# A change to a kernel

A Trainium2 kernel in raw Bass. Each change is traced through the code before it is run; then its result is given, and at the end why.

## The inputs

From the reference program:

~~~python
D_MODEL = 1024
BATCH = 1
SEQ = 1024
DEPTH = 1
EPS = 1e-6
CONV_DIM = 512
CONV_WIDTH = 31
NSA_HEADS = 8
NSA_KV_HEADS = 2
HEAD_DIM = 64
NSA_GROUP = NSA_HEADS // NSA_KV_HEADS
NSA_Q_DIM = NSA_HEADS * HEAD_DIM
NSA_KV_DIM = NSA_KV_HEADS * HEAD_DIM
CMP_LEN = 32
CMP_STRIDE = 16
CMP_HIDDEN = 128
SEL_BLOCK = 64
SEL_TOPK = 16
WINDOW = 512
Q_BLOCK = 128
FORCE_SCORE = 1e4
LRU_DIM = 512
LRU_HEADS = 8
LRU_BLOCK = LRU_DIM // LRU_HEADS
LRU_CONV_WIDTH = 4
LRU_C = 8.0
FFN_DIM = ((-(-8 * D_MODEL // 3)) + 255) // 256 * 256
IN_SIZES = [2 * CONV_DIM, NSA_Q_DIM, 6 * NSA_KV_DIM, 3 * NSA_HEADS, LRU_DIM, LRU_DIM]
IN_DIM = sum(IN_SIZES)
IN_SPLITS = [int(v) for v in np.cumsum(IN_SIZES)[:-1]]
N_BRANCH = 3
kernel_name = "hybrid_conv_nsa_rglru_adaln"
~~~

The reference program's inputs, by name, type and shape:

~~~text
x: float32 [1, 1024, 1024]
c: float32 [1, 1024]
w_mod: float32 [1, 1024, 6144]
b_mod: float32 [1, 6144]
norm_mix: float32 [1, 1024]
norm_ffn: float32 [1, 1024]
w_in: float32 [1, 1024, 3352]
conv_w_dw: float32 [1, 31, 512]
conv_b_dw: float32 [1, 512]
conv_ln_g: float32 [1, 512]
conv_ln_b: float32 [1, 512]
conv_w_out: float32 [1, 512, 1024]
nsa_pe_k: float32 [1, 32, 64]
nsa_w_ck1: float32 [1, 2048, 128]
nsa_w_ck2: float32 [1, 128, 64]
nsa_pe_v: float32 [1, 32, 64]
nsa_w_cv1: float32 [1, 2048, 128]
nsa_w_cv2: float32 [1, 128, 64]
nsa_w_out: float32 [1, 512, 1024]
lru_w_conv: float32 [1, 4, 512]
lru_b_conv: float32 [1, 512]
lru_w_a: float32 [1, 8, 64, 64]
lru_b_a: float32 [1, 512]
lru_w_x: float32 [1, 8, 64, 64]
lru_b_x: float32 [1, 512]
lru_lam: float32 [1, 512]
lru_w_out: float32 [1, 512, 1024]
w_merge: float32 [1, 1024, 3072]
b_merge: float32 [1, 3072]
w_out: float32 [1, 1024, 1024]
w_ffn_in: float32 [1, 1024, 5632]
w_ffn_out: float32 [1, 2816, 1024]
final_norm: float32 [1024]
~~~

## The kernel

This version passes the check below. Parts that the changes do not touch are left out, as marked.

~~~python
from contextlib import ExitStack
import numpy as np
import concourse.bass as bass
from concourse import mybir
F32 = mybir.dt.float32
F32R = mybir.dt.float32r
ALU = mybir.AluOpType
ACT = mybir.ActivationFunctionType
AX = mybir.AxisListType
P = 128
S = 1024
D = 1024
KT = D // P
TT = S // P
HW = 512
EPS = 1e-6
CONV = 512
CC = CONV // P
TAPS = 31
LTAPS = 4
HD = 64
HEADS = 8
CMP_LEN, CMP_STRIDE = 32, 16
NCMP = (S - CMP_LEN) // CMP_STRIDE + 1
# ... lines 25 to 38 left out
KC_, VC_, VS_, VW_, GA_ = 0, 1, 2, 3, 4
NUX = 14
FIRST = 11
LOOPED = 4
KB = 1024
def build(nc, t, out):
    ctx = ExitStack()
    with ctx:
# ... lines 47 to 51 left out
        PS = ctx.enter_context(nc.psum_tensor("PS", [P, 8, HW], F32))
        HH = at("HH", [P, KT, S], F32R, 0)
        HL = at("HL", [P, KT, S], F32R, 32)
        CV = at("CV", [P, CC + 1, S], F32, 64)
        UX = at("UX", [P, NUX, S], F32, 84)
        WR = at("WR", [P, KT, P], F32, 158)
        WH = at("WH", [P, 2, KT, P], F32R, 162)
        WL = at("WL", [P, 2, KT, P], F32R, 170)
        X = at("X", [P, TT, D], F32, 84)
        WM = at("WM", [P, 4, 2 * D], F32, 116)
        ACC0 = at("ACC0", [P, 2 * D], F32, 196)
        HT = at("HT", [P, 2, HW], F32, 190)
# ... lines 64 to 66 left out
        ACC = at("ACC", [P, D], F32, 186)
# ... lines 68 to 70 left out
        PET = at("PET", [P, 2, CMP_LEN // 2], F32, 114)
        HID = at("HID", [P, 2, NCMP], F32, 112)
# ... lines 73 to 81 left out
        PB = at("PB", [P, 2, 1728], F32, 178)
        QS = at("QS", [P, S], F32, 191.5)
        OT = at("OT", [P, 2, P], F32, 195.5)
        PT = at("PT", [P, 2, 4, P], F32, 196.5)
# ... lines 86 to 90 left out
        MA = at("MA", [P, 4, S], F32, 132)
        MB = at("MB", [P, 4, S], F32, 178)
        XR = at("XR", [P, S], F32, 152)
        RA = at("RA", [P, S], F32, 194)
        RI = at("RI", [P, S], F32, 198)
        SQ = at("SQ", [P, CC, HW], F32, 116)
# ... lines 97 to 101 left out
        DG = at("DG", [P, KT, P], F32, 124)
# ... lines 103 to 106 left out
        WOH = [at("WOH0", [P, KT, HW], F32R, 84), at("WOH1", [P, KT, HW], F32R, 132)]
        WOL = [at("WOL0", [P, KT, HW], F32R, 100), at("WOL1", [P, KT, HW], F32R, 180)]
        X1 = at("X1", [P, TT, D], F32, 148)
        XN = at("XN", [P, 4, D], F32, 64)
        HT2 = at("HT2", [P, 2, HW], F32, 80)
# ... lines 112 to 124 left out
        IDENT = at("IDENT", [P, P], F32, CO)
        ONES = at("ONES", [P, P], F32, CO + 0.5)
# ... lines 127 to 131 left out
        WAX = at("WAX", [P, 2, P], F32, CO + 2.78125)
# ... lines 133 to 136 left out
        SSQ, RSTD, RTMP = sm(0, 8), sm(8, 8), sm(16, 8)
        GSC, GSH = sm(24, 8), sm(32, 8)
# ... lines 139 to 151 left out
        stack_loaded, stack_t, cols_ready = sem("stack_loaded"), sem("stack_t"), sem("cols_ready")
        x_loaded = [sem(f"x_loaded{i}") for i in range(4)]
        wm_loaded = [sem(f"wm_loaded{i}") for i in range(4)]
        wm_used, acc0_ready, mod0_mm, mod_ready = sem("wm_used"), sem("acc0_ready"), sem("mod0_mm"), sem("mod_ready")
# ... lines 156 to 161 left out
        f1, f2, f3 = FormSems("h1"), FormSems("h2"), FormSems("final")
# ... lines 163 to 166 left out
        r1, r3 = RingSems("in"), RingSems("ffn")
# ... lines 168 to 184 left out
        y_mm, y_used, sum_done, lru_step = sem("y_mm"), sem("y_used"), sem("sum_done"), sem("lru_step")
        dg_ready, gb_mm, gb_ready = sem("dg_ready"), sem("gb_mm"), sem("gb_ready")
        m_hi, m_ready = sem("m_hi"), sem("m_ready")
        wo_loaded = [sem("wo_loaded0"), sem("wo_loaded1")]
        wo_scaled, wo_hi, wo_lo, wo_mm, x1_done = (sem("wo_" + n) for n in ("scaled", "hi", "lo", "mm", "x1"))
        x1_loaded = [sem(f"x1_loaded{i}") for i in range(4)]
        wf_loaded, wf_scaled, wf_hi, wf_lo = (sem("wf_" + n) for n in ("loaded", "scaled", "hi", "lo"))
        f_gate, f_prod, f_hi, f_lo = (sem("f_" + n) for n in ("gate", "prod", "hi", "lo"))
        o_mm, o_added = sem("o_mm"), sem("o_added")
        fn_loaded, rows_ready, out_stored = sem("fn_loaded"), sem("rows_ready"), sem("out_stored")
        def products(pe, bank, w, wl, slot, half, r, a=0, e=3 * KT):
            for n in range(a, e):
                wt, h = ((w, HH), (w, HL), (wl, HH))[n // KT]
                k = n % KT
                last = pe.matmul(PS[:, bank, :], wt[:, slot, k, :], h[:, k, half * HW:(half + 1) * HW],
                                 start=(n == 0), stop=(n == 3 * KT - 1))
            if e == 3 * KT:
                last.then_inc(r.mm, 1)
# ... lines 203 to 212 left out
        STEPS = [(qi, g) for qi in reversed(range(TT)) for g in range(2)]
        NST = len(STEPS)
# ... lines 215 to 219 left out
        GI, TI, OI = [], [], {}
        ng = nt = 0
        for u in range(NST):
# ... lines 223 to 228 left out
        OI[NST - 1] = nt
        nt += 1
        assert ng % 2 == 0 and nt % 2 == 0
        BESIDE = [(1 + u // 3, 8 * (u % 3), 8 * (u % 3) + 8) for u in range(6)] + \
                 [(3 + v // 2, 12 * (v % 2), 12 * (v % 2) + 12) for v in range(8)] + [(7, 0, 6), (7, 6, 12)]
        TAIL = ((12, 18), (18, 24))
# ... lines 235 to 241 stand in the diff
        w_in = t["w_in"][0].rearrange("(k p) n -> p k n", p=P)
        w_mod = t["w_mod"][0].rearrange("(k p) n -> k p n", p=P)
        x_t = t["x"][0].rearrange("(t p) d -> p t d", p=P)
        KV = 2 * CONV + HEADS * HD
        LCOL = KV + 6 * P + 3 * HEADS
        CHUNKS = [(KV, KC_), (KV + P, VC_), (KV + 3 * P, VS_), (KV + 5 * P, VW_), (KV + 6 * P, GA_), (KV + 2 * P, KS_),
# ... lines 248 to 253 stand in the diff
            for name, (a, n) in ROWS.items():
                src = t[name] if name == "c" else t[name][0:1, :]
                sp.dma_start(STK[a:a + n, 0, :], src.rearrange("a (r p) -> (a r) p", p=P)).then_inc(stack_loaded, 16)
            for c in range(CC):
                sp.dma_start(STK[TAPS * c:TAPS * (c + 1), 1, :], t["conv_w_dw"][0, :, c * P:(c + 1) * P]).then_inc(stack_loaded, 16)
                sp.dma_start(STK[LTAPS * c:LTAPS * (c + 1), 2, :], t["lru_w_conv"][0, :, c * P:(c + 1) * P]).then_inc(stack_loaded, 16)
            for i in range(4):
                sp.dma_start(X[:, 2 * i:2 * i + 2, :], x_t[:, 2 * i:2 * i + 2, :]).then_inc(x_loaded[i], 16)
# ... lines 262 to 265 left out
            def load_first(i):
                c0, u = CHUNKS[i]
                if i:
                    sp.wait_ge(r1.lo, i)
                if c0 is None:
                    for g in range(2):
                        a = 2 * CONV + g * 4 * HD + (u - QQ) * HD
# ... lines 273 to 280 stand in the diff
            def load_w1(a):
# ... lines 282 to 289 stand in the diff
                    sp.wait_ge(f1.turned, 16)
                    for a, kv in enumerate("kv"):
                        sp.dma_start(W2[:, a, :], t[f"nsa_w_c{kv}2"][0]).then_inc(w2_loaded, 16)
# ... lines 293 to 296 left out
            with sp.Fori(0, 4) as j:
                for q, c0 in enumerate((0, CONV, LCOL, LCOL + CONV)):
                    sp.wait_ge(r1.lo, LOOPED * j + FIRST + q)
                    sp.dma_start(WR[:], w_in[:, :, bass.ds(j * P + c0, P)]).then_inc(r1.loaded[0], 16)
# ... lines 301 to 303 left out
            def load_gate_chunk(br, c, s_):
                gate(sp, r1.lo, 2 * c + (8 * br + s_ + 27))
                sp.dma_start(WR[:], wm[:, :, bass.ds(c * P + (s_ * 4 * P + (1, 2, 0)[br] * D), P)]).then_inc(r1.loaded[0], 16)
            def load_output_chunk(br, c, s_, first=False):
                if not first:
                    gate(sp, y_mm, 2 * c + (8 * br + s_ - 1))
# ... lines 310 to 319 left out
            def load_wax(c, first=False):
                if first:
# ... lines 322 to 324 left out
                for a, w in enumerate((t["lru_w_a"], t["lru_w_x"])):
# ... lines 326 to 343 left out
            def load_wo(q):
                ks = slice(4 * (q % 2), 4 * (q % 2) + 4)
# ... lines 346 to 383 left out
        def _(pool):
# ... lines 385 to 427 left out
            def lo3(i, slot):
                pool.wait_ge(r3.hi, i + 1)
                pool.tensor_tensor(WL3[:, slot], WR3[:, slot], WH3[:, slot].bitcast(F32), ALU.subtract).then_inc(r3.lo, 1)
            def scale(m):
# ... lines 432 to 436 left out
            scale(0)
            def ffn(m, last):
                for fi in range(2):
                    if not (last and fi):
# ... lines 441 to 443 left out
                    pool.tensor_tensor(FL[:, fi, :], FT[:].rearrange("p a b -> p (a b)"), FH[:, fi, :].bitcast(F32),
                                       ALU.subtract).then_inc(f_lo, 1)
                    if fi == 0:
                        pool.wait_ge(wf_hi, m + 1)
                        pool.tensor_tensor(WFL[:], WFR[:], WFH[:].bitcast(F32), ALU.subtract).then_inc(wf_lo, 1)
                    elif not last:
                        scale(m + 1)
            with pool.Fori(0, FP - 1) as m:
# ... lines 452 to 454 left out
        def _(act):
            def stats(src, f, half, junk, waits):
                for i in range(4 * half, 4 * half + 4):
                    waits(i)
                    if i:
                        act.wait_ge(f.square, i)
                    act.activation(junk[:], src[:, i, :], ACT.Square, accum_out=SSQ[:, i:i + 1]).then_inc(f.square, 1)
                act.wait_ge(f.recip, half + 1)
                act.activation(RSTD[:, 4 * half:4 * half + 4], RTMP[:, 4 * half:4 * half + 4], ACT.Sqrt).then_inc(f.rstd, 1)
            def form(f, half, scale, shift, ht):
                for b in range(8 * half, 8 * half + 8):
                    k = b % KT
                    act.wait_ge(f.turned, b + 1)
                    if b >= 2:
                        act.wait_ge(f.ready, b - 1)
                    act.activation(ht[:, b % 2, :], PS[:, 4 + b % 4, :], ACT.Identity,
# ... lines 471 to 479 stand in the diff
            def put(i, dst, bank, func=ACT.Copy):
                for half in range(2):
# ... lines 482 to 488 stand in the diff
                ch.link(act.activation(CB[:, a:a + 1], PS[:, 7, 0:1], ACT.Copy))
                if a:
# ... lines 491 to 493 left out
            def cross(a):
# ... lines 495 to 497 left out
                for g in range(2):
                    o = 1 - g
# ... lines 500 to 506 stand in the diff
                        act.activation(V[:, 4 * (b % 2):4 * (b % 2) + 4, b // 2, :], PS[:, 4 + b, :].rearrange("p (t f) -> p t f", t=4),
                                       ACT.Copy).then_inc(v_ready, 1)
                    act.wait_ge(vt_turned, 5)
                    logits = PS[:, 4, 0:TT * 3 * HEADS].rearrange("p (a b) -> p a b", b=3)
# ... lines 511 to 516 stand in the diff
                if i == 7:
                    act.wait_ge(cmp2_mm, 1)
                    act.activation(KC[:, 0:NCMP], PS[:, 5, 0:NCMP], ACT.Copy).then_inc(kvc_ready, 1)
# ... lines 520 to 523 left out
            act.activation(VC[0:NCMP, :], PS[0:NCMP, 5, 0:P], ACT.Copy).then_inc(kvc_ready, 1)
            act.wait_ge(r1.out, 2 * FIRST)
            act.wait_ge(const_set, 10)
            act.activation(QS[:], UX[:, QQ, :], ACT.Copy, scale=QSC).then_inc(att_q, 1)
            act.wait_ge(att_q, 1)
            with act.Fori(0, 4) as j:
                def exps(u):
                    qi, g = STEPS[u]
                    b, K, Kw = u % 2, P * (qi + 1), P * (min(qi, WIN // P) + 1)
                    act.wait_ge(att_mx, NST * j + u + 1)
                    for n, (a, e) in enumerate(((0, K), (S, S + Kw), (S + WIN + P, S + WIN + P + NCMP))):
                        act.activation(PB[:, b, a:e], PB[:, b, a:e], ACT.Exp, bias=NM[b][:, n:n + 1], scale=SLOPE[:, g:g + 1],
                                       accum_out=DEN[b][:, n:n + 1]).then_inc(att_ex, 1)
                def evac(u):
                    qi, g = STEPS[u]
                    n = len(tiles(qi))
                    for k in range(NGR[u]):
# ... lines 541 to 544 left out
                        act.activation(PT[:, GI[u][k] % 2, 0:m, :], PS[:, 4 + TI[u][k] % 2, 0:m * P].rearrange("p (a b) -> p a b", b=P),
                                       ACT.Copy).then_inc(att_ev, 1)
                def put_o(u):
                    qi = STEPS[u][0]
                    gate(act, att_tg, nt * j + OI[u] + 1)
                    act.activation(UX[:, bass.ds(j + QQ, 1), qi * P:(qi + 1) * P], PS[:, 4 + OI[u] % 2, 0:P], ACT.Copy).then_inc(att_ev, 1)
                def put_half(h):
# ... lines 552 to 556 left out
                    cols = slice(half * HW, (half + 1) * HW)
                    dst = (CV[:, bass.ds(j + 1, 1), cols], SG[:, half, :], UX[:, bass.ds(j + LX, 1), cols], UX[:, bass.ds(j + LG, 1), cols])[q]
                    gate(act, r1.mm, 8 * j + (2 * FIRST + h + 1))
                    act.activation(dst, PS[:, 7, :], ACT.Sigmoid if q == 1 else ACT.Copy).then_inc(r1.out, 1)
                    if half:
                        hi(None, (FIRST + q) % 2, 64 * j + (16 * (FIRST + q + 3) + EXTRA))
                def next_queries():
                    act.activation(QSC, QSC, ACT.Copy, scale=SLOPES[0] / SLOPES[1]).then_inc(att_qsc, 1)
                    act.wait_ge(att_sc, NST * j + NST)
# ... lines 566 to 599 left out
            def lru(c, first=False):
                sig(0, c, 0, first)
                gate(act, lru_r, c + 1)
                ba, bx = ROWS["lru_b_a"][0], ROWS["lru_b_x"][0]
                act.activation(RA[:], PS[:, 6:8, :], ACT.Sigmoid, bias=COLS[:, bass.ds(c + ba, 1)]).then_inc(lru_rr, 1)
                gate(act, lru_i, c + 1)
                act.activation(RI[:], PS[:, 6:8, :], ACT.Sigmoid, bias=COLS[:, bass.ds(c + bx, 1)]).then_inc(lru_ab, 1)
                x0 = UX[:, bass.ds(c + LX, 1), :]
                act.activation(x0, RA[:], ACT.Tanh, scale=SP8[:, bass.ds(c, 1)]).then_inc(lru_ab, 1)
                gate(act, lru_ab, 3 * c + 2)
                act.activation(RA[:], RA[:], ACT.Exp, scale=NSP8[:, bass.ds(c, 1)]).then_inc(lru_ab, 1)
                lg = UX[:, bass.ds(c + LG, 1), :]
                act.activation(lg, lg, ACT.Gelu_apprx_tanh).then_inc(lru_gelu, 1)
                gate(act, lru_v, c + 1)
                act.activation(x0, x0, ACT.Sqrt).then_inc(lru_sq, 1)
                sig(0, c, 1)
            act.wait_ge(lru_x, 1)
            lru(0, True)
            with act.Fori(1, 4) as c:
                lru(c)
            act.wait_ge(y_lru_ready, CC)
            act.activation(YH[1][:], UX[:, LG:LG + CC, :], ACT.Copy).then_inc(y_hi, 1)
            act.wait_ge(conv_steps, CC * TAPS)
            sig(1, 0, 0)
            for half in range(2):
                cols = slice(half * HW, (half + 1) * HW)
# ... lines 626 to 628 left out
                else:
                    act.wait_ge(y_mm, 8)
# ... lines 631 to 637 left out
            for c in range(CC):
                act.wait_ge(ln_norm, 2)
                act.activation(CV[:, c, :], CV[:, c, :], ACT.Silu, bias=col("conv_ln_b", c),
                               scale=col("conv_ln_g", c)).then_inc(y_conv_ready, 1)
            act.wait_ge(gb_mm, 2)
            act.wait_ge(y_conv_ready, CC)
            act.activation(YH[2][:], CV[:, 0:CC, :], ACT.Copy).then_inc(y_hi, 1)
            with act.Fori(2, 4) as c:
                sig(1, c, 0)
                sig(1, c, 1)
            def wo_hi_part(q):
                act.wait_ge(wo_scaled, q + 1)
                ks = slice(4 * (q % 2), 4 * (q % 2) + 4)
                act.activation(WOH[q // 2][:, ks, :], (WOA, WOR)[q // 2][:, ks, :], ACT.Copy).then_inc(wo_hi, 1)
# ... lines 652 to 654 left out
            wo_hi_part(1)
            with act.Fori(1, 3) as c:
                sig(2, c, 0)
# ... lines 658 to 669 stand in the diff
                act.wait_ge(r3.loaded[slot], loaded)
                if mm is not None:
                    act.wait_ge(r3.mm, mm)
                act.activation(WH3[:, slot], WR3[:, slot], ACT.Copy).then_inc(r3.hi, 1)
            for half in range(2):
                stats(X1, f2, half, JUNK2, lambda i: act.wait_ge(x1_done, TT + i + 1))
                form(f2, half, GSC2, GSH2, HT2)
# ... lines 677 to 679 left out
            def ffn(m, first, last):
                for fi in range(2):
                    for half in range(2):
                        act.wait_ge(r3.mm, 8 * m + 4 * fi + half + 1)
                        if not (first and fi == 0):
                            act.wait_ge(f_prod, 4 * m + 2 * fi - 1 + half)
                        act.activation(SA[:, half, :], PS[:, half, :], ACT.Silu).then_inc(f_gate, 1)
                    if not (last and fi):
                        ffn_hi(0, 32 * m + 16 * fi + 32)
                        ffn_hi(1, 32 * m + 16 * fi + 32, 8 * m + 4 * fi + 4)
                    act.wait_ge(f_prod, 4 * m + 2 * fi + 2)
                    if not first:
                        act.wait_ge(o_mm, 16 * m)
                    act.activation(FH[:, fi, :], FT[:].rearrange("p a b -> p (a b)"), ACT.Copy).then_inc(f_hi, 1)
                    if fi == 0:
                        act.wait_ge(wf_scaled, m + 1)
                        act.activation(WFH[:], WFR[:], ACT.Copy).then_inc(wf_hi, 1)
            ffn(0, True, False)
            with act.Fori(1, FP - 1) as m:
# ... lines 699 to 703 left out
        def _(pe):
# ... lines 705 to 707 left out
            pe.transpose(PS[:, 1, 0:CC * TAPS], STK[0:CC * TAPS, 1, :], IDENT[0:CC * TAPS, 0:CC * TAPS])
            pe.transpose(PS[:, 2, 0:CC * LTAPS], STK[0:CC * LTAPS, 2, :], IDENT[0:CC * LTAPS, 0:CC * LTAPS]).then_inc(stack_t, 1)
            def turn(src, f, half, at0, blocks=range(KT)):
                pe.wait_ge(f.xhat, 4 * half + 4)
                for b in (8 * half + k for k in blocks):
                    k = b % KT
                    if b >= 4:
                        pe.wait_ge(f.plain, b - 3)
# ... lines 716 to 729 stand in the diff
                pe.wait_ge(v_ready, 4)
                if a:
                    pe.wait_ge(kvc_ready, 1)
# ... lines 733 to 739 left out
                for l in range(nl):
                    last = pe.matmul(PS[:, 7, 0:1], W1[:, l, :], PET[:, a, l:l + 1], start=(l == 0), stop=(l == nl - 1))
                last.then_inc(cmp_mm, 1)
            def compress_out(a):
                pe.wait_ge(hid_ready, a + 1)
                for g in range(2):
                    if a == 0:
                        last = pe.matmul(PS[g * HD:(g + 1) * HD, 5, 0:NCMP], W2[:, 0, :], HID[:, g, 0:NCMP], start=True, stop=True)
                    else:
                        last = pe.matmul(PS[0:NCMP, 5, g * HD:(g + 1) * HD], HID[:, g, 0:NCMP], W2[:, 1, :], start=True, stop=True)
                last.then_inc(cmp2_mm, 1)
            for i in range(FIRST):
                pe.wait_ge(r1.lo, i + 1)
# ... lines 753 to 758 stand in the diff
                    pe.wait_ge(mp_used, KT * (m + 1))
                    if m == 3:
                        pe.wait_ge(v_ready, 6)
                    for k in range(KT):
                        last = pe.matmul(PS[:, 4, k:k + 1], ACC[:, k * P:(k + 1) * P], ONES[:, 0:1], start=True, stop=True)
                    last.then_inc(mod_mm, 1)
                if i == 5:
                    pe.wait_ge(r1.out, 10)
                    pe.wait_ge(modc_done, 3)
                    for b in range(4):
                        for k in range(4):
                            tok = 4 * (b % 2) + k
                            last = pe.transpose(PS[:, 4 + b, k * P:(k + 1) * P], UX[:, VS_ + b // 2, tok * P:(tok + 1) * P], IDENT[:])
                        last.then_inc(vt_turned, 1)
                    n = 3 * HEADS
                    pe.wait_ge(v_ready, 1)
                    for tok in range(TT):
                        last = pe.transpose(PS[:, 4, tok * n:(tok + 1) * n], UX[0:n, GA_, tok * P:(tok + 1) * P], IDENT[0:n, 0:n])
                    last.then_inc(vt_turned, 1)
# ... lines 778 to 785 left out
            pe.wait_ge(r1.out, 2 * FIRST)
            pe.wait_ge(modc_done, 4)
            pe.wait_ge(table_made, 7)
            with pe.Fori(0, 4) as j:
                def scores(u):
                    qi, g = STEPS[u]
                    rows = slice(g * HD, (g + 1) * HD)
                    q = QS[rows, qi * P:(qi + 1) * P]
                    K, Kw = P * (qi + 1), P * (min(qi, WIN // P) + 1)
                    if u:
                        pe.wait_ge(att_mx, NST * j + u)
                    for b, (a, e) in enumerate(((0, min(K, HW)), (HW, K))):
                        if e > a:
                            pe.matmul(PS[:, b, 0:e - a], q, UX[rows, KS_, a:e], start=True, stop=True)
                    for b, (a, e) in enumerate(((K - Kw, K - Kw + min(Kw, HW)), (K - Kw + HW, K))):
                        if e > a:
                            pe.matmul(PS[:, 2 + b, 0:e - a], q, UX[rows, KW_, a:e], start=True, stop=True)
                    pe.matmul(PS[:, 3, P:P + NCMP], q, KC[rows, 0:NCMP], start=True, stop=True).then_inc(att_sc, 1)
                def beside(h, a, e):
                    q, half = h // 2, h % 2
                    if a == 0:
                        pe.wait_ge(r1.out, 8 * j + (2 * FIRST + h))
                        pe.wait_ge(r1.lo, LOOPED * j + (FIRST + q + 1))
                    products(pe, 7, WH, WL, (FIRST + q) % 2, half, r1, a, e)
                def turn_p(u, k):
# ... lines 811 to 813 left out
                    for i, (br, kt, a) in enumerate(tiles(qi)[4 * k:4 * k + 4]):
                        m = NCMP if br == 2 else P
                        last = pe.transpose(PS[0:m, 4 + TI[u][k] % 2, i * P:(i + 1) * P], PB[:, u % 2, a:a + m], IDENT[:])
# ... lines 817 to 821 left out
                def pv(u, k):
# ... lines 823 to 827 left out
                    for n in range(4 * k, min(4 * k + 4, len(ts))):
# ... lines 829 to 831 left out
                        last = pe.matmul(PS[:, 6, br * HD:(br + 1) * HD], PT[0:m, GI[u][k] % 2, n - 4 * k, :], v,
# ... lines 833 to 860 left out
            def merge(br, c, s_, between=None, first=False):
# ... lines 862 to 879 left out
                for half in range(2):
                    for n in range(nk):
                        w, y = terms[n // CC]
                        last = pe.matmul(PS[:, 4 + half, :], w[:, s_, n % CC, :], y[:, n % CC, half * HW:(half + 1) * HW],
                                         start=(n == 0), stop=(n == nk - 1))
                last.then_inc(y_mm, 1)
            def lru_products(a, c):
                for half in range(2):
                    last = pe.matmul(PS[:, 6 + half, :], WAX[:, a, :], XR[:, half * HW:(half + 1) * HW], start=True, stop=True)
                last.then_inc((lru_r, lru_i)[a], 1)
            def lru(c, first=False):
                def r_part():
                    pe.wait_ge(wax_loaded, 64 * c + 64)
                    pe.wait_ge(lru_x, c + 1)
                    if not first:
                        pe.wait_ge(lru_ab, 3 * c)
                    lru_products(0, c)
                merge(0, c, 0, r_part, first)
                pe.wait_ge(lru_rr, c + 1)
                lru_products(1, c)
                merge(0, c, 1)
            lru(0, True)
            with pe.Fori(1, 4) as c:
                lru(c)
            def ln_sums():
                pe.wait_ge(lru_ab, 12)
                pe.wait_ge(conv_steps, CC * TAPS)
                for half in range(2):
                    for c in range(CC):
                        last = pe.matmul(PS[:, 6 + half, :], ONES[:], CV[:, c, half * HW:(half + 1) * HW], start=(c == 0), stop=(c == CC - 1))
                    last.then_inc(ln_sum, 1)
            def ln_vars(half):
                pe.wait_ge(ln_sq, half + 1)
                for c in range(CC):
                    last = pe.matmul(PS[:, 6 + half, :], ONES[:], SQ[:, c, :], start=(c == 0), stop=(c == CC - 1))
                last.then_inc(ln_var, 1)
# ... lines 916 to 920 left out
            def spread(n):
# ... lines 922 to 925 left out
                for b in range(2):
                    last = pe.matmul(PS[:, 6 + b, :], ONES[:], DG[:, 4 * b:4 * b + 4, :].rearrange("p a b -> p (a b)"), start=True, stop=True)
                last.then_inc(gb_mm, 1)
            for n in range(2):
                merge(1, 1, n, lambda: spread(n))
            with pe.Fori(2, 4) as c:
                merge(1, c, 0)
                merge(1, c, 1)
# ... lines 934 to 960 stand in the diff
                pe.wait_ge(wf_lo, m + 1)
                for tok in range(TT):
                    rows = slice(tok * P, (tok + 1) * P)
                    for nh in range(2):
                        i = 2 * tok + nh
# ... lines 966 to 968 left out
                        for h, w in ((FH, WFH), (FH, WFL), (FL, WFH)):
                            for fi in range(2):
                                last = pe.matmul(PS[:, 4 + i % 4, :], h[:, fi, rows], w[:, fi, nh * HW:(nh + 1) * HW],
                                                 start=(n == 0), stop=(n == 5))
                                n += 1
                        last.then_inc(o_mm, 1)
            def ffn(m, first):
# ... lines 976 to 984 stand in the diff
            ffn(0, True)
            with pe.Fori(1, FP) as m:
# ... lines 987 to 989 left out
        def _(dve):
# ... lines 991 to 994 left out
            dve.tensor_copy(CW[:], PS[:, 1, 0:CC * TAPS].rearrange("p (c t) -> p c t", c=CC))
            link(dve.tensor_copy(LCW[:], PS[:, 2, 0:CC * LTAPS].rearrange("p (c t) -> p c t", c=CC)))
            dve.sem_inc(cols_ready, 1)
            ccol = col("c", 0, 8)
            def mod0(k):
                dve.wait_ge(wm_loaded[k % 4], 16 * (k // 4 + 1))
                if k == 0:
                    ins = dve.tensor_scalar(ACC0[:], WM[:, 0, :], ccol[:, 0:1], None, ALU.mult)
                else:
                    dve.wait_ge(wm_used, k)
                    ins = dve.scalar_tensor_tensor(ACC0[:], WM[:, k % 4, :], ccol[:, k:k + 1], ACC0[:], ALU.mult, ALU.add)
                ins.then_inc(wm_used, 1)
            def rstd(f, half):
                a = slice(4 * half, 4 * half + 4)
                dve.wait_ge(f.square, 4 * half + 4)
# ... lines 1010 to 1017 stand in the diff
                    dve.tensor_copy(HH[:, k, cols], ht[:, b % 2, :]).then_inc(f.hi, 1)
# ... lines 1019 to 1029 stand in the diff
            dve.sem_inc(acc0_ready, 1)
            dve.wait_ge(mod0_mm, 1)
            link(dve.tensor_tensor(MODC[:, 0:16], PS[:, 3, 0:16], col("b_mod", 0, 16), ALU.add))
            dve.tensor_copy(GSH, MODC[:, 0:8]).then_inc(mod_ready, 1)
            dve.scalar_tensor_tensor(GSC, MODC[:, 8:16], 1.0, col("norm_mix", 0, 8), ALU.add, ALU.mult).then_inc(mod_ready, 1)
            split(f1, 0, HT)
            split(f1, 1, HT)
# ... lines 1037 to 1050 left out
            def stage(a):
                nl = CMP_LEN // 2
                dve.wait_ge(r1.out, 2 * a + 2)
# ... lines 1054 to 1056 left out
                for g in range(2):
                    rows = slice(g * HD, (g + 1) * HD)
                    src = UX[rows, KC_ + a, :].rearrange("p (c l o) -> p o l c", o=2, l=nl // 2)
                    for o, dst in ((g, ST2[rows, g]), (1 - g, ST[rows])):
                        for h in range(2):
                            ls = slice(h * nl // 2, (h + 1) * nl // 2)
# ... lines 1063 to 1078 left out
            def tap(c, shift, first=False):
                w = CW[:, bass.ds(c, 1), TAPS - 1 - shift].rearrange("p a -> p a")
                res, src = CV[:, bass.ds(c, 1), shift:S], CV[:, bass.ds(c + 1, 1), 0:S - shift]
                if not first:
                    dve.wait_ge(conv_steps, TAPS * c + shift)
                if shift == 0:
                    ins = dve.tensor_scalar(res, src, w, COLS[:, bass.ds(c + ROWS["conv_b_dw"][0], 1)], ALU.mult, ALU.add)
                else:
                    ins = dve.scalar_tensor_tensor(res, src, w, res, ALU.mult, ALU.add)
                ins.then_inc(conv_steps, 1)
            def pair(j, first):
                ch = Chain(dve, att_step, LINKS * j)
                def maxima(u):
# ... lines 1092 to 1095 left out
                    gate(dve, att_sc, NST * j + u + 1)
                    flat = PS[:].rearrange("p b n -> p (b n)")
                    for n, (o, s_, bias) in enumerate((
# ... lines 1099 to 1104 left out
                def outputs(u):
                    qi, g = STEPS[u]
                    r = RR[u % 2]
                    dve.wait_ge(att_ex, 3 * NST * j + 3 * u + 3)
# ... lines 1109 to 1119 left out
                def glu():
                    for half in range(2):
                        v = CV[:, bass.ds(j + 1, 1), half * HW:(half + 1) * HW]
                        dve.wait_ge(r1.out, 8 * j + (2 * FIRST + 3 + half))
# ... lines 1124 to 1126 left out
                for u in range(NST):
                    if u < NST - 1:
                        maxima(u + 1)
                    if u <= GLU_AT and not first:
                        for shift in range(*FAR_AT[u]):
                            tap(j - 1, shift)
# ... lines 1133 to 1139 stand in the diff
                ch.link(dve.tensor_scalar(SLOPE, SLOPE, SLOPES[1] / SLOPES[0], None, ALU.mult))
                ch.link(dve.tensor_scalar(NSLOPE, NSLOPE, SLOPES[1] / SLOPES[0], None, ALU.mult))
                assert ch.n == LINKS
            pair(0, True)
            with dve.Fori(1, 4) as j:
# ... lines 1145 to 1159 left out
            def add_branch(br, c, s_):
                e = 2 * c + (8 * br + s_)
                for half in range(2):
                    cols = slice(half * HW, (half + 1) * HW)
                    dst = (MA, MB)[s_][:, bass.ds(c, 1), cols]
                    ps = PS[:, 4 + half:5 + half, :]
                    dve.wait_ge(r1.out, 2 * e + (54 + half + 1))
                    dve.wait_ge(y_mm, e + 1)
                    if br == 0:
                        dve.tensor_tensor(dst, gm(br, half).unsqueeze(1), ps, ALU.mult).then_inc(y_used, 1)
                    else:
                        dve.tensor_tensor(YT[:].unsqueeze(1), gm(br, half).unsqueeze(1), ps, ALU.mult).then_inc(y_used, 1)
                        dve.wait_ge(y_used, 2 * e + half + 1)
                        ins = dve.tensor_tensor(dst, dst, YT[:].unsqueeze(1), ALU.add)
# ... lines 1174 to 1180 stand in the diff
                lb = ROWS["lru_b_conv"][0]
                def w(n):
                    return LCW[:, bass.ds(c, 1), n].rearrange("p a -> p a")
                ch.link(dve.tensor_scalar(xr, x0, w(3), COLS[:, bass.ds(c + lb, 1)], ALU.mult, ALU.add))
                for sh in range(1, LTAPS):
                    ins = dve.scalar_tensor_tensor(xr[:, :, sh:S], x0[:, :, 0:S - sh], w(3 - sh), xr[:, :, sh:S], ALU.mult, ALU.add)
                    if sh < LTAPS - 1:
                        ch.link(ins)
                    else:
                        ins.then_inc(lru_x, 1)
                        dve.wait_ge(lru_x, c + 1)
                add_branch(0, c, 0)
                dve.wait_ge(lru_ab, 3 * c + 3)
                ch.link(dve.tensor_tensor(RI[:], RI[:], XR[:], ALU.mult))
                ch.link(dve.tensor_tensor(XR[:], RA[:], RA[:], ALU.mult))
                dve.scalar_tensor_tensor(x0, xr, 1.0, x0, ALU.add, ALU.mult).then_inc(lru_v, 1)
                dve.wait_ge(lru_sq, c + 1)
                ch.link(dve.tensor_tensor(ri, ri, x0, ALU.mult))
                ch.link(dve.tensor_tensor_scan(XR[:], RA[:], RI[:], 0.0, ALU.mult, ALU.add))
                lg = UX[:, bass.ds(c + LG, 1), :]
# ... lines 1201 to 1217 stand in the diff
            for half in range(2):
                cols = slice(half * HW, (half + 1) * HW)
                dve.wait_ge(ln_sum, half + 1)
                dve.scalar_tensor_tensor(CV[:, 0:CC, cols], over_c(PS[:, 6 + half, :]), -1.0 / CONV, CV[:, 0:CC, cols],
                                         ALU.mult, ALU.add).then_inc(ln_cent, 1)
            add_branch(1, 0, 0)
            add_branch(1, 0, 1)
# ... lines 1225 to 1228 left out
            for half in range(2):
                cols = slice(half * HW, (half + 1) * HW)
# ... lines 1231 to 1243 left out
            add_branch(1, 1, 0)
            spread_rows(1)
            add_branch(1, 1, 1)
            dve.wait_ge(y_hi, 2)
            dve.tensor_tensor(YL[2][:], CV[:, 0:CC, :], YH[2][:].bitcast(F32), ALU.subtract).then_inc(y_lo, 1)
            with dve.Fori(2, 4) as c:
                add_branch(1, c, 0)
                add_branch(1, c, 1)
# ... lines 1252 to 1258 left out
            def lo_wo(q):
                dve.wait_ge(wo_hi, q + 1)
                ks = slice(4 * (q % 2), 4 * (q % 2) + 4)
                dve.tensor_tensor(WOL[q // 2][:, ks, :], (WOA, WOR)[q // 2][:, ks, :], WOH[q // 2][:, ks, :].bitcast(F32),
                                  ALU.subtract).then_inc(wo_lo, 1)
            dve.wait_ge(gb_ready, 1)
            add_branch(2, 0, 0)
            add_branch(2, 0, 1)
            scale_wo(0)
# ... lines 1268 to 1279 stand in the diff
                lo_wo(q)
            def add_out(i):
                tok, cols = i % TT, slice((i // TT) * HW, (i // TT + 1) * HW)
                dve.wait_ge(wo_mm, i + 1)
                dve.wait_ge(x1_loaded[tok // 2], 16)
                dve.tensor_tensor(X1[:, tok, cols], X1[:, tok, cols], PS[:, i % 4, :], ALU.add).then_inc(x1_done, 1)
            def xhat(half):
                rstd(f2, half)
                for i in range(4):
                    if half and i == 0:
                        dve.wait_ge(f2.turned, 8)
                    dve.tensor_scalar(XN[:, i, :], X1[:, 4 * half + i, :], RSTD[:, 4 * half + i:4 * half + i + 1], None,
# ... lines 1292 to 1300 stand in the diff
                for half in range(2):
                    dve.wait_ge(f_gate, 4 * m + 2 * fi + half + 1)
                    dve.wait_ge(r3.mm, 8 * m + 4 * fi + 3 + half)
                    if not (first and fi == 0):
                        dve.wait_ge(f_lo, 2 * m + fi)
                    dve.tensor_tensor(FT[:, half, :], SA[:, half, :], PS[:, 2 + half, :], ALU.mult).then_inc(f_prod, 1)
            def add_ffn(m):
                for i in range(16):
                    tok, cols = i // 2, slice((i % 2) * HW, (i % 2 + 1) * HW)
                    dve.wait_ge(o_mm, 16 * m + i + 1)
                    dve.tensor_tensor(X1[:, tok, cols], X1[:, tok, cols], PS[:, 4 + i % 4, :], ALU.add).then_inc(o_added, 1)
            product(0, 0, True)
            product(0, 1, True)
            with dve.Fori(1, FP) as m:
# ... lines 1315 to 1320 left out
            for i in range(TT):
                if i % 4 == 0:
                    rstd(f3, i // 4)
                dve.scalar_tensor_tensor(X1[:, i, :], X1[:, i, :], RSTD[:, i:i + 1], FNB[:], ALU.mult, ALU.mult).then_inc(rows_ready, 1)
# ... lines 1325 to 1341 left out
~~~

## The check

Each version is built for the chip and then run in the instruction-level simulator with its race detector on. The run must end, and the outputs must be finite and agree with the reference within bounds. A version can fail by a data race, a semaphore race, a deadlock, NaN or inf, wrong values, a read of memory that it has not written, or a refusal by the build. The simulator fills memory that was never written with NaN and refuses most reads of bytes that still belong to an earlier tile. The race detector takes semaphore waits and drains, with what follows from them, as order. Queue order serves between TensorE's matmuls and transposes, except in the row-tile case below; on another engine it does not order a compute instruction's write after an earlier compute instruction's read, whatever the distance. It also counts as data races, when nothing orders them, two engines on one PSUM bank and 32-partition quadrant, reads included; two matmuls from different row tiles of one tiling mode into one bank and quadrant; and two Pool instructions in which different Q7 cores both read or both write the same 16 partitions, the cores being counted from each operand's start partition. A wait on an engine's compute instruction covers its earlier compute instructions. Most reads of SBUF or PSUM bytes last written under another tensor's name are refused, padding included.

## Change 1, to the kernel above

~~~diff
--- before.py
+++ after.py
@@ -235,7 +235,7 @@
         ENDS = {u: h for u, (h, a, e) in enumerate(BESIDE) if e == 3 * KT}
         GLU_AT = 9
         LINKS = 5 * NST + 2 + 2
-        NEAR = 2 * (NST - GLU_AT - 1)
+        NEAR = 3 * (NST - GLU_AT - 1)
         FAR_AT = [(u * (TAPS - NEAR) // (GLU_AT + 1) + NEAR, (u + 1) * (TAPS - NEAR) // (GLU_AT + 1) + NEAR) for u in range(GLU_AT + 1)]
         for h in range(HEADS):
             assert SLOPES[h] == 2.0 ** round(np.log2(SLOPES[h]))
@@ -248,6 +248,7 @@
                   (KV + 4 * P, KW_)] + [(None, QQ + j) for j in range(4)]
         LANDS = [16 * (i + 1) + 16 * max(0, i - 6) for i in range(FIRST)]
         EXTRA = 16 * 4
+        M_ORDER = [k for c in range(4) for k in (c, c + 4)]
         block = ctx.enter_context(nc.Block())
         @block.sync
         def _(sp):
@@ -273,8 +274,8 @@
                         sp.dma_start(WR[:, :, g * HD:(g + 1) * HD], w_in[:, :, a:a + HD]).then_inc(r1.loaded[0], 16)
                 else:
                     sp.dma_start(WR[:], w_in[:, :, c0:c0 + P]).then_inc(r1.loaded[0], 16)
-            def load_mod(m):
-                for k in range(KT):
+            def load_mod(m, h):
+                for k in range(4 * h, 4 * h + 4):
                     if m or k >= 2:
                         sp.wait_ge(mp_used, KT * m + k - 1)
                     sp.dma_start(MP[:, k % 2, :], w_mod[k, :, (m + 2) * D:(m + 3) * D]).then_inc(mp_loaded[k % 2], 16)
@@ -282,8 +283,8 @@
                 sp.dma_start(W1[:], t[f"nsa_w_c{'kv'[a]}1"][0].rearrange("(l p) n -> p l n", p=P)).then_inc(w1_loaded[a], 16)
             for i in range(FIRST):
                 load_first(i)
-                if i % 2 and i < 8:
-                    load_mod(i // 2)
+                if 1 <= i <= 8:
+                    load_mod((i - 1) // 2, (i - 1) % 2)
                 if i == 3:
                     sp.wait_ge(f1.square, TT)
                     load_w1(0)
@@ -471,9 +472,10 @@
                                    bias=shift[:, k:k + 1], scale=scale[:, k:k + 1]).then_inc(f.plain, 1)
             for half in range(2):
                 stats(X, f1, half, JUNK, lambda i: act.wait_ge(x_loaded[i // 2], 16))
-            act.wait_ge(mod_ready, 2)
-            for half in range(2):
-                form(f1, half, GSC, GSH, HT)
+                act.wait_ge(f1.square, 4 * half + 4)
+                act.wait_ge(f1.rstd, half + 1)
+                for i in range(4 * half, 4 * half + 4):
+                    act.activation(X[:, i, :], X[:, i, :], ACT.Copy, scale=RSTD[:, i:i + 1]).then_inc(f1.xhat, 1)
             def hi(i, slot, loaded):
                 act.wait_ge(r1.loaded[0], loaded)
                 act.activation(WH[:, slot], WR[:], ACT.Copy).then_inc(r1.hi, 1)
@@ -482,7 +484,10 @@
                     act.wait_ge(r1.mm, 2 * i + 1 + half)
                     act.activation(dst[:, half * HW:(half + 1) * HW], PS[:, bank + half, :], func).then_inc(r1.out, 1)
             hi(0, 0, LANDS[0])
+            act.wait_ge(mod_ready, 2)
+            form(f1, 0, GSC, GSH, HT)
             hi(1, 1, LANDS[1])
+            form(f1, 1, GSC, GSH, HT)
             ch = Chain(act, act_step)
             def hidden(a):
                 act.wait_ge(cmp_mm, a + 1)
@@ -500,7 +505,8 @@
                     act.dma_start(ST2[o * HD:(o + 1) * HD, g, :, :], ST[g * HD:(g + 1) * HD, :, :]).then_inc(st_crossed, 16)
             for i in range(FIRST):
                 put(i, UX[:, CHUNKS[i][1], :], 2 * (i % 2))
-                hi(i + 2, i % 2, LANDS[i + 2] if i + 2 < FIRST else 16 * (i + 3) + EXTRA)
+                if i != 5:
+                    hi(i + 2, i % 2, LANDS[i + 2] if i + 2 < FIRST else 16 * (i + 3) + EXTRA)
                 if i == 5:
                     for b in range(4):
                         act.wait_ge(vt_turned, b + 1)
@@ -511,6 +517,7 @@
                     gates = GT[:].rearrange("p t (h b) -> p (t h) b", b=3)
                     act.activation(gates[:, :, 0:2], logits[:, :, 1:3], ACT.Sigmoid).then_inc(v_ready, 1)
                     act.activation(gates[:, :, 2:3], logits[:, :, 0:1], ACT.Sigmoid).then_inc(v_ready, 1)
+                    hi(i + 2, i % 2, LANDS[i + 2])
                     cross(0)
                 if i == 6:
                     hidden(0)
@@ -658,12 +665,13 @@
                 sig(2, c, 1)
             for s_ in range(2):
                 sig(2, 3, s_)
-            act.wait_ge(y_mm, 24)
-            act.wait_ge(sum_done, 32)
-            for k in range(KT):
+            act.wait_ge(r1.mm, 102)
+            for k in M_ORDER:
+                act.wait_ge(sum_done, 32 if k == KT - 1 else 18 + 4 * (k % 4) + 2 * (k // 4))
                 m = (MA, MB)[k // 4][:, k % 4, :]
                 act.activation(HH[:, k, :], m, ACT.Copy).then_inc(m_hi, 1)
             act.wait_ge(m_ready, KT)
+            act.wait_ge(y_mm, 24)
             wo_hi_part(2)
             wo_hi_part(3)
             def ffn_hi(slot, loaded, mm=None):
@@ -716,14 +724,13 @@
                     for i in range(4):
                         last = pe.transpose(PS[:, 4 + b % 4, i * P:(i + 1) * P], src[:, at0 + i, k * P:(k + 1) * P], IDENT[:])
                     last.then_inc(f.turned, 1)
+            turn(X, f1, 0, 0, range(4))
             pe.wait_ge(acc0_ready, 1)
             for j in range(16):
                 last = pe.matmul(PS[:, 3, j:j + 1], ACC0[:, j * P:(j + 1) * P], ONES[:, 0:1], start=True, stop=True)
             last.then_inc(mod0_mm, 1)
-            turn(X, f1, 0, 0)
-            turn(X, f1, 1, 4)
-            pe.wait_ge(f1.ready, 16)
-            pe.wait_ge(cols_ready, 1)
+            turn(X, f1, 0, 0, range(4, KT))
+            turn(X, f1, 1, 4, range(4))
             def compress_in(a):
                 nl = CMP_LEN // 2
                 pe.wait_ge(w2_loaded, 16 * 4)
@@ -753,6 +760,15 @@
                 if i >= 2:
                     pe.wait_ge(r1.out, 2 * (i - 1))
                 for half in range(2):
+                    if i == 0:
+                        pe.wait_ge(f1.ready, 8 * half + 8)
+                        if half == 0:
+                            pe.wait_ge(mod_ready, 2)
+                            products(pe, 0, WH, WL, 0, 0, r1, 0, 12)
+                            turn(X, f1, 1, 4, range(4, 6))
+                            products(pe, 0, WH, WL, 0, 0, r1, 12, 24)
+                            turn(X, f1, 1, 4, range(6, KT))
+                            continue
                     products(pe, 2 * (i % 2) + half, WH, WL, i % 2, half, r1)
                 if i % 2 and i < 8:
                     m = i // 2
@@ -934,27 +950,32 @@
             with pe.Fori(0, 4) as c:
                 merge(2, c, 0)
                 merge(2, c, 1)
-            pe.wait_ge(m_ready, KT)
             pe.wait_ge(r1.out, 102)
             pe.wait_ge(gb_ready, 2)
+            def rows_out(nh, tok, k, n):
+                last = None
+                for z, (h, w) in enumerate(((HH, WOH[nh]), (HH, WOL[nh]), (HL, WOH[nh]))):
+                    last = pe.matmul(PS[:, tok % 4, :], h[:, k, tok * P:(tok + 1) * P], w[:, k, :],
+                                     start=(n + z == 0), stop=(n == KT - 1 and z == 2))
+                return last
+            pe.wait_ge(wo_lo, 2)
+            for n, k in enumerate(M_ORDER):
+                pe.wait_ge(m_ready, n + 1)
+                for tok in range(4):
+                    last = rows_out(0, tok, k, n)
+                    if n == KT - 1:
+                        last.then_inc(wo_mm, 1)
             for nh in range(2):
-                pe.wait_ge(wo_lo, 2 * nh + 2)
-                for tok in range(TT):
-                    rows = slice(tok * P, (tok + 1) * P)
+                if nh:
+                    pe.wait_ge(wo_lo, 4)
+                for tok in range(4 * (1 - nh), TT):
                     i = TT * nh + tok
-                    if i >= 4:
-                        pe.wait_ge(x1_done, i - 3)
-                    n = 0
-                    for h, w in ((HH, WOH[nh]), (HH, WOL[nh]), (HL, WOH[nh])):
-                        for k in range(KT):
-                            last = pe.matmul(PS[:, i % 4, :], h[:, k, rows], w[:, k, :], start=(n == 0), stop=(n == 3 * KT - 1))
-                            n += 1
+                    pe.wait_ge(x1_done, i - 3)
+                    for k in range(KT):
+                        last = rows_out(nh, tok, k, k)
                     last.then_inc(wo_mm, 1)
-                    if i == TT + 6:
-                        turn(XN, f2, 0, 0, range(4))
-            turn(XN, f2, 0, 0, range(4, KT))
-            turn(XN, f2, 1, 0)
-            pe.wait_ge(f2.ready, 16)
+                    if i in (TT + 5, TT + 6):
+                        turn(XN, f2, 0, 0, range(4) if i == TT + 5 else range(4, KT))
             pe.wait_ge(x1_done, 16)
             def out_mm(m):
                 pe.wait_ge(f_lo, 2 * m + 2)
@@ -976,9 +997,13 @@
                 for q in range(4):
                     pe.wait_ge(r3.lo, 4 * m + q + 1)
                     if not (first and q < 2):
-                        pe.wait_ge(f_prod, 4 * m + 2 * (q // 2))
+                        pe.wait_ge((f_gate, f_prod)[q % 2], 4 * m + 2 * (q // 2))
                     for half in range(2):
+                        if first and q == 0:
+                            pe.wait_ge(f2.ready, 8 * half + 8)
                         products(pe, 2 * (q % 2) + half, WH3, WL3, q % 2, half, r3)
+                        if first and q == 0 and half == 0:
+                            turn(XN, f2, 1, 0)
                     if q == 1 and not first:
                         out_mm(m - 1)
                         pe.wait_ge(o_added, 16 * m)
@@ -1010,8 +1035,8 @@
                 link(dve.tensor_scalar(RTMP[:, a], SSQ[:, a], 1.0 / D, EPS, ALU.mult, ALU.add))
                 dve.reciprocal(RTMP[:, a], RTMP[:, a]).then_inc(f.recip, 1)
                 dve.wait_ge(f.rstd, half + 1)
-            def split(f, half0, ht):
-                for b in range(8 * half0, 8 * half0 + 8):
+            def split(f, half0, ht, blocks=range(KT)):
+                for b in (8 * half0 + k for k in blocks):
                     half, k = b // KT, b % KT
                     cols = slice(half * HW, (half + 1) * HW)
                     dve.wait_ge(f.plain, b + 1)
@@ -1019,11 +1044,9 @@
                     dve.wait_ge(f.hi, b + 1)
                     dve.tensor_tensor(HL[:, k, cols], ht[:, b % 2, :], HH[:, k, cols].bitcast(F32), ALU.subtract).then_inc(f.ready, 1)
             mod0(0)
-            for i in range(TT):
-                if i % 4 == 0:
-                    mod0(1 + i // 4)
-                    rstd(f1, i // 4)
-                dve.tensor_scalar(X[:, i, :], X[:, i, :], RSTD[:, i:i + 1], None, ALU.mult).then_inc(f1.xhat, 1)
+            for half in range(2):
+                mod0(1 + half)
+                rstd(f1, half)
             for k in range(3, KT):
                 mod0(k)
             dve.wait_ge(wm_used, KT)
@@ -1133,7 +1156,7 @@
                     if u == GLU_AT:
                         glu()
                     if u > GLU_AT:
-                        for shift in range(2 * (u - GLU_AT - 1), 2 * (u - GLU_AT)):
+                        for shift in range(3 * (u - GLU_AT - 1), 3 * (u - GLU_AT)):
                             tap(j, shift, first and shift == 0)
                     outputs(u)
                 dve.wait_ge(conv_steps, TAPS * j + NEAR)
@@ -1174,7 +1197,7 @@
                         ins.then_inc(sum_done, 1)
                         dve.wait_ge(sum_done, 2 * e + (half + 1 - 16))
             N_LRU = 8
-            def lru(c):
+            def lru(c, taps=()):
                 ch = Chain(dve, lru_step, N_LRU * c)
                 x0 = UX[:, bass.ds(c + LX, 1), :]
                 xr, ri, ra = XR[:].unsqueeze(1), RI[:].unsqueeze(1), RA[:].unsqueeze(1)
@@ -1201,17 +1224,17 @@
                 dve.wait_ge(lru_gelu, c + 1)
                 ch.link(dve.tensor_tensor(lg, lg, xr, ALU.mult))
                 dve.sem_inc(y_lru_ready, 1)
+                for shift in taps:
+                    tap(CC - 1, shift)
                 add_branch(0, c, 1)
                 assert ch.n == N_LRU
-            lru(0)
-            for shift in range(NEAR, NEAR + 10):
-                tap(CC - 1, shift)
-            with dve.Fori(1, 4) as c:
+            middle = (NEAR + TAPS) // 2
+            lru(0, range(NEAR, middle))
+            lru(1, range(middle, TAPS))
+            with dve.Fori(2, 4) as c:
                 lru(c)
             dve.wait_ge(y_hi, 1)
             dve.tensor_tensor(YL[1][:], UX[:, LG:LG + CC, :], YH[1][:].bitcast(F32), ALU.subtract).then_inc(y_lo, 1)
-            for shift in range(NEAR + 10, TAPS):
-                tap(CC - 1, shift)
             dve.wait_ge(conv_steps, CC * TAPS)
             def over_c(ap):
                 return ap.unsqueeze(1).to_broadcast([P, CC, HW])
@@ -1268,12 +1291,17 @@
             scale_wo(1)
             lo_wo(0)
             lo_wo(1)
-            with dve.Fori(1, 4) as c:
+            with dve.Fori(1, 3) as c:
                 add_branch(2, c, 0)
                 add_branch(2, c, 1)
-            for k in range(KT):
-                dve.wait_ge(m_hi, k + 1)
-                dve.tensor_tensor(HL[:, k, :], (MA, MB)[k // 4][:, k % 4, :], HH[:, k, :].bitcast(F32), ALU.subtract).then_inc(m_ready, 1)
+            def m_lo(ks):
+                for k in ks:
+                    dve.wait_ge(m_hi, M_ORDER.index(k) + 1)
+                    dve.tensor_tensor(HL[:, k, :], (MA, MB)[k // 4][:, k % 4, :], HH[:, k, :].bitcast(F32), ALU.subtract).then_inc(m_ready, 1)
+            add_branch(2, 3, 0)
+            m_lo(M_ORDER[:4])
+            add_branch(2, 3, 1)
+            m_lo(M_ORDER[4:])
             for q in (2, 3):
                 scale_wo(q)
             for q in (2, 3):
@@ -1292,9 +1320,10 @@
                                       ALU.mult).then_inc(f2.xhat, 1)
             for i in range(2 * TT):
                 add_out(i)
-                if i == TT + 4:
+                if i == TT + 3:
                     xhat(0)
-            split(f2, 0, HT2)
+                if i in (TT + 5, TT + 6):
+                    split(f2, 0, HT2, range(4) if i == TT + 5 else range(4, KT))
             xhat(1)
             split(f2, 1, HT2)
             def product(m, fi, first):
~~~

### Trace

1. Hunks in order.
- `NEAR` goes from 2 to 3 per step; `FAR_AT` follows.
- `M_ORDER` is added.
- `load_mod(m, h)` loads half a chunk at SP trips 1 to 8 (MP, `mp_used`, `mp_loaded`).
- Act scales X in place (`f1.xhat`); `form(f1, …)` is interleaved with `hi(0)` and `hi(1)`.
- `hi(7)` moves after the gate activations.
- Act's HH writes follow `M_ORDER` with partial `sum_done`; `y_mm` 24 moves below them.
- PE's f1 turns (banks 4-7) are split around the first products (bank 0).
- The output product runs k-outer for tok 0-3 (banks 0-3); the f2 turns move.
- PE's ffn takes `f_gate` for even q, and the second f2 turn goes inside the first product.
- DVE loses the f1 scaling; `split` takes blocks; taps move into `lru(0)` and `lru(1)`; `m_lo` is split; `xhat(0)` comes one step earlier.

2. Taps. NST = 16 and GLU_AT = 9, so NEAR = 3·6 = 18. `range(3 * (u - GLU_AT - 1), 3 * (u - GLU_AT))` gives 0-2 at u = 10 and 15-17 at u = 15. `FAR_AT[0]` starts at 18 and `FAR_AT[9]` ends at 13+18 = 31. For c = 3 the remainder is 18..30: middle = 24, `lru(0)` takes 18-23 and `lru(1)` 24-30. The first of these waits `conv_steps` ≥ 93+18 = 111, the count that ends pair 3. Each tap waits for the previous one, and 124 is reached. `lru(1)` as a static call uses chain base 8, and `Fori(2, 4)` continues at 16.

3. Does the split load starve anyone? PE at i = 1 waits `mp_used` 8, so it needs `load_mod(0, 1)`, issued after `load_first(2)`, which waits `r1.lo` 2. PE's own products at i = 1 already need `r1.lo` 2. At i = 3, 5 and 7 the needed half follows `load_first(4)`, `(6)` and `(8)`, that is `r1.lo` 4, 6 and 8, again what those products waited for. Across halves `KT * m + k - 1` leaves the slot rule unchanged. The consumer of MP is among left-out lines, so its place in its queue cannot be checked.

4. `hi(7)` now follows vt_turned 5. PE's five turns at i = 5 need `r1.out` 10, `modc_done` 3 and `v_ready` 1. `modc_done` 3 needs `mp_used` 24, hence SP trip 6 and `r1.lo` 6. None of these needs `hi(7)`. Slot 1 is free, since `put(5)` waited `r1.mm` 12, and LANDS[7] = 128+16 = 144 is the value the generic call passed.

5. Act's X scaling. The Square reads of X[:, i] are followed by a write on the same engine; `act.wait_ge(f1.square, 4 * half + 4)` orders it. RSTD is Act's own output, held by `f1.rstd` half+1. DVE's `rstd` supplies `f.recip` without needing xhat. PE waits xhat 4 or 8. A [P,1] scale is a legal pointer operand for ACTIVATE, as the Trainium skill's ScalarE page states.

6. The f1 cycle. PE turns b = 0-3 with no `plain` wait, then does the ACC0 matmuls. DVE raises `mod_ready` 2. Act has done `hi(0)` and forms b = 0-7; PE's b = 4-7 need plain 1-4, and its b = 8-11 need plain 5-8. Act's `hi(1)` needs SP's `load_first(1)`, which needs `r1.lo` 1, from `hi(0)`. PE at i = 0 needs `r1.lo` 1 and `f1.ready` 8, then n = 0-11. Turns 12 and 13 need plain 9 and 10, from Act's second form; turns 14 and 15 need 11 and 12. DVE's split follows. Nothing circles. SP's `f1.turned` 16 at i = 3 is reached inside i = 0.

7. Could `put(0)` overwrite X before turns 14 and 15 read it, since `r1.mm` 1 comes earlier? UX slot 0 is 84-88 KiB, while those turns read X tiles 4-7 at 100-116. Besides, `put` is after `form(f1, 1)`, which waits `f1.turned` 16. Bank 0 and the removed `cols_ready`: `mod_ready` is a later DVE increment on the same engine and covers it.

8. `sum_done` for e = 16+2c+s ends at 18+4c+2s. The formula gives k = 0: 18, k = 4: 20, k = 6: 28, and k = 7: 32. HH's old readers are PE's `products` calls, 22+32+48 = 102 increments, so `r1.mm` 102 closes the overwrite. HL's writer reaches it through `m_hi`.

9. Does DVE block itself? `m_lo(M_ORDER[:4])` comes before `add_branch(2, 3, 1)` and needs `m_hi` 4, hence sum_done 24 and `r1.mm` 102. That gate product needs `y_used` only up to `add_branch(2, 3, 0)`, which precedes. The second half needs 32 and follows. WOH1 (132-148) lies on MA and WOL1 (180-196) on MB. Act keeps `m_ready` 8 before `wo_hi_part(2)`, and `lo_wo(2)` waits on that.

10. Output product. PE takes `m_ready` n+1 in the same order as DVE writes. Each tok owns a bank, with start at n+z = 0 and stop at n = 7, z = 2, so no start clears another group. wo_mm 1-4 come in order. Then i = 4 waits x1_done 1 and i = 15 waits 12; the bank is tok%4 = i%4.

11. `split(f2, 0, …)` now writes HH and HL while PE still computes i = 14 and 15. The split writes columns 0-511; tok 6 and 7 read 768-1023. The last readers of 0-511 are i = 8-11, and DVE passed wo_mm 12 in `add_out(11)`. Progress: `xhat(0)` needs x1_done 12, given by `add_out(11)`. PE's turns 4-7 need plain 4, hence ready 2, from the split after `add_out(13)`. Banks 4-5 were last read by `add_branch`, before x1_done.

12. ffn. Even q writes banks 0-1, read only by Act's Silu; `f_gate` 4m+2(q//2) counts exactly those reads. Odd q writes banks 2-3, read by DVE, and keeps `f_prod`. Bank 0 at q = 0 follows x1_done 16.

13. Is there a cycle at the second f2 turn? PE now waits `r3.lo` 1 before `turn(XN, f2, 1, 0)`. `lo3(0)` needs `r3.hi` 1, from an `ffn_hi` call. If that call came after `form(f2, 1, …)`, it would wait for that turn and all would stop. The definition ends just above `for half in range(2):`, and the calls lie in the left-out lines straight after `form(f2, half, …)`, which may belong to that loop's body. The printed lines do not decide it. If a call follows half 0, half 0 needs only turns already issued at i = 13 and 14. The remaining order closes: products half 0 on `f2.ready` 8, turn on xhat 8, half 1 on `f2.ready` 16.

14. Weighing: no printed line yields a fault. The riskiest new access is the early split into HH beside the last output products, closed by the disjoint columns and `dve.wait_ge(wo_mm, i + 1)`. The remaining doubt is a deadlock through `r3.lo` in step 13, and less so through the unseen MP consumer. The forecast is a pass, with a hang as the main alternative.

Verdict before the run: it passes the check (chance of passing: 66 in 100).

### Result

The version passed the check.

## Why change 1 passed

A near version deadlocked:

~~~text
DeadlockException: Deadlock detected!
simulate(): machine quiescent with 54 timeline(s) still parked — deadlock:
  core 0 I-176: parked on SemWait { wait: SyncWait { sync_type: semaphore, id: 159, ant_name: Some("mp_used"), wait_mode: sem_ge_imm, wait_value: Some(1), wait_reg: None }, receive_overhead_ns: 0 }
  core 0 I-2318: parked on SemWait { wait: SyncWait { sync_type: semaphore, id: 126, ant_name: Some("h1_plain"), wait_mode: sem_ge_imm, wait_value: Some(9), wait_reg: None }, receive_overhead_ns: 29 }
~~~

From that version to this one:

~~~diff
--- before.py
+++ after.py
@@ -284,6 +284,6 @@
             for i in range(FIRST):
                 load_first(i)
-                if i < 8:
-                    load_mod(i // 2, i % 2)
+                if 1 <= i <= 8:
+                    load_mod((i - 1) // 2, (i - 1) % 2)
                 if i == 3:
                     sp.wait_ge(f1.square, TT)
~~~

The easiest place to break is the SP queue around the first two loads. `form(f1, 1, GSC, GSH, HT)` now stands behind `hi(1, 1, LANDS[1])` on Act, and `hi` waits `r1.loaded[0]` 32, which only `load_first(1)` completes. In the near version SP ran `load_mod(0, 0)` at i = 0. At k = 2 its `sp.wait_ge(mp_used, KT * m + k - 1)` is `mp_used` 1, the wait in the message, so `load_first(1)` was never issued. Act then never reached the second form and `h1_plain` stayed at 8.

The parked wait for 9 fits DVE's `split` at b = 8 or PE's `turn` at b = 12; the message does not say which. The consumer that raises `mp_used` is in left-out lines, likely DVE code after `split(f1, 1, HT)`, which closes the cycle.

`if 1 <= i <= 8:` keeps it right. `load_first(1)` needs only `r1.lo` 1, which follows from `hi(0, 0, LANDS[0])`, before either form. SP may then park on `mp_used` 1 while Act, PE and DVE finish the second half. The rule comes from the code and the message: an in-order queue parked on a wait issues nothing behind it.

On a chip. No chip run of this version is shown, and a pass in the simulator leaves that open.

The trace in hindsight. The forecast was right. Step 6 decided it, with "Act's `hi(1)` needs SP's `load_first(1)`", but it did not ask whether `load_mod(0, 0)` could stand in front of that load. Step 3 tested only the second halves, `load_mod(0, 1)` onward, so the order that the near version broke was never tested by name.

Steps 3 and 4 left the MP consumer unseen, step 9's claim about `y_used` leans on the left-out waits of `merge`, and step 13 left the `ffn_hi` calls open. The pass settles that none of these hangs in the simulator. By step 13's own reasoning it also shows that the first `ffn_hi` call stands before `form(f2, 1, …)` on Act, since that form waits for a turn that PE issues only after `r3.lo` 1; the exact line is not printed.

To carry over. When a change moves work behind a load on one engine and reorders the queue that issues that load, check that no wait ahead of the load depends, through other engines, on the moved work.
